# A change to a kernel

A Trainium2 kernel in raw Bass. Each change is traced through the code before it is run; then its result is given, and at the end why.

## The inputs

From the reference program:

~~~python
D_MODEL = 1024
BATCH = 1
SEQ = 512
DEPTH = 2
GRID_W = 64
CTX_LEN = 256
HEAD_DIM = 64
ATTN_HEADS = 8
KV_HEADS = 2
Q_PER_KV = ATTN_HEADS // KV_HEADS
ATTN_WIDTH = ATTN_HEADS * HEAD_DIM
KV_WIDTH = KV_HEADS * HEAD_DIM
WINDOW = 128
BLOCK = 128
FOURIER_GROUPS = 4
FOURIER_GROUP_DIM = 64
FOURIER_WIDTH = FOURIER_GROUPS * FOURIER_GROUP_DIM
CONV_GROUPS = 4
CONV_WIDTH = 256
CONV_TAPS = 3
MIX_WIDTH = ATTN_WIDTH + FOURIER_WIDTH + CONV_WIDTH
PROJ_SIZES = (ATTN_WIDTH, KV_WIDTH, KV_WIDTH, ATTN_WIDTH,
              FOURIER_WIDTH, FOURIER_WIDTH,
              CONV_WIDTH, CONV_WIDTH, CONV_WIDTH, CONV_WIDTH)
PROJ_WIDTH = 2 * ATTN_WIDTH + 2 * KV_WIDTH + 2 * FOURIER_WIDTH + 4 * CONV_WIDTH
ROPE_FREQS = HEAD_DIM // 4
ROPE_BASE = 10000.0
NORM_EPS = 1e-6
A_HEADS = 6
A_PAIRS = ((128, 1), (512, 4), (2048, 16))
B_HEADS = 4
B_QK_DIM = 32
B_V_DIM = 2 * B_QK_DIM
C_HEADS = 6
C_Q_LORA = 256
C_KV_LORA = 128
C_NOPE = 64
C_ROPE = 32
C_V = 64
ROPE_THETA = 10000.0
def setup_inputs(seed=0):
    out = dict(first_inputs(seed))
    for name, value in second_inputs(seed + 1).items():
        if name != "x":
            out[name + "_2"] = value
    return out
def setup_inputs(seed=0):
    import zlib
    import numpy as np
    out = dict(_drawn_inputs(seed))
    spreads = {}
    factors = {'b_mod': 2.918,
     'sink': 8.0,
     'conv_b': 8.0,
     'q_norm_g_2': 8.0,
     'kv_norm_g_2': 8.0,
     'diff_lambda_2': 7.142,
     'subln_g_2': 6.466}
    for name, (base, spread) in spreads.items():
        noise = np.random.default_rng([zlib.crc32(name.encode()), seed]).standard_normal(out[name].shape)
        drawn = base * np.exp(spread * noise) if base else spread * noise
        out[name] = __import__('jax').numpy.asarray(drawn.astype(out[name].dtype))
    for name, factor in factors.items():
        out[name] = (out[name] * factor).astype(out[name].dtype)
    return out
~~~

## The kernel

This version passes the check below. Parts that the changes do not touch are left out, as marked.

~~~python
from contextlib import ExitStack
import numpy as np
import concourse.bass as bass
from concourse import mybir
F32 = mybir.dt.float32
F32R = mybir.dt.float32r
ALU = mybir.AluOpType
ACT = mybir.ActivationFunctionType
AX_X = mybir.AxisListType.X
P = 128
D = 1024
KD = D // P
SEQ, CTX, DEPTH = 512, 256, 2
XT, CT = SEQ // P, CTX // P
TOK = SEQ + CTX
NT = XT + CT
# ... lines 17 to 33 left out
class Signal:
    def __init__(self, nc, ctx, seen, name):
        self.sem = ctx.enter_context(nc.semaphore(name))
        self.seen = seen.setdefault(name, {})
        self.count = 0
    def nth(self, key, by=1):
        self.count += by
        self.seen[key] = self.count
        return by
    def name_latest(self, key):
        self.seen[key] = self.count
    def at(self, key):
        return self.seen.get(key, 1)
    def after(self, key):
        return self.sem, self.at(key)
# ... lines 49 to 103 left out
def _program(nc, I, out, seen):
    ctx = ExitStack()
    with ctx:
        base = -(-nc.sbuf_base // 64) * 64
        names = {}
        def at(name, shape, off, dt=F32):
            n = 4 * int(np.prod(shape[1:]))
            assert base + off + n <= nc.sbuf_usable_end, (name, off, n)
            names[name] = (off, n)
            return nc.alloc_sbuf_tensor_at(name, shape, dt, offset=base + off)
# ... lines 114 to 122 left out
        ident = put("ident", [P, P])
# ... lines 124 to 129 left out
        mod = put("mod", [P, 2, 24])
        mod_a = put("mod_a", [P, 2, KD])
# ... lines 132 to 141 left out
        res = put("res", [P, XT, D])
        res_c_at = off
        res_c = put("res_c", [P, CT, D])
        ph = off
        h_hi = put("h_hi", [P, KD, TOK], F32R)
        h_lo = put("h_lo", [P, KD, TOK], F32R)
        mix_at = off
        q1 = put("q1", [P, 4, TOK])
        k1 = put("k1", [P, TOK])
        ga = put("ga", [P, 4, TOK])
        gf = put("gf", [P, 2, TOK])
        cz = put("cz", [P, 2, TOK])
        cb = put("cb", [P, 2, TOK])
        v1 = put("v1", [P, NT, P])
        uf_at = off
# ... lines 157 to 166 left out
        mod_row = put("mod_row", [4, 2, 256])
# ... lines 168 to 173 stand in the diff
        four = at("four", [P, 2, 2, TOK], names["h_hi"][0] + 4 * 4 * TOK)
        conv_y = at("conv_y", [P, 2, TOK], names["h_lo"][0] + 4 * 4 * TOK)
        sc = at("sc", [P, 4, 5 * P + 8], names["h_hi"][0])
        pt = at("pt", [P, 2, 5 * P], names["h_lo"][0])
        k_twice = at("k_twice", [P, KVH, TOK], names["h_lo"][0] + 4 * 2 * 5 * P, F32R)
        k_lo = [at(f"k_lo{g}", [P, TOK], names[where][0], F32R) for g, where in enumerate(("cos1", "k1"))]
        assert names["sin1"][0] == names["cos1"][0] + names["cos1"][1] and 4 * TOK <= names["cos1"][1] + names["sin1"][1]
# ... lines 181 to 184 left out
        y1 = at("y1", [P, NT, D], mix_at)
# ... lines 186 to 233 left out
        ps = ctx.enter_context(nc.psum_tensor("ps", [P, 8, 512], F32))
# ... lines 235 to 257 left out
        s_hi = Signal(nc, ctx, seen, "hi")
        s_hi_c = Signal(nc, ctx, seen, "hi_c")
# ... lines 260 to 271 left out
        s_lo = Signal(nc, ctx, seen, "lo")
        s_lo_c = Signal(nc, ctx, seen, "lo_c")
        s_mixed = Signal(nc, ctx, seen, "mixed")
        s_mm = Signal(nc, ctx, seen, "mm")
        s_mod = Signal(nc, ctx, seen, "mod")
        s_mod_c = Signal(nc, ctx, seen, "mod_c")
        s_mod_out = Signal(nc, ctx, seen, "mod_out")
        s_mod_row = Signal(nc, ctx, seen, "mod_row")
        s_mod_x = Signal(nc, ctx, seen, "mod_x")
        s_normed = Signal(nc, ctx, seen, "normed")
        s_nt = Signal(nc, ctx, seen, "nt")
# ... lines 283 to 286 left out
        s_proj = Signal(nc, ctx, seen, "proj")
# ... lines 288 to 300 left out
        s_scores = Signal(nc, ctx, seen, "scores")
# ... lines 302 to 307 stand in the diff
        s_stored = Signal(nc, ctx, seen, "stored")
# ... lines 309 to 327 left out
        s_x_final = Signal(nc, ctx, seen, "x_final")
        s_x_landed = [Signal(nc, ctx, seen, f"x_landed{i}") for i in range(3)]
        s_xn = Signal(nc, ctx, seen, "xn")
        s_xt = Signal(nc, ctx, seen, "xt")
        s_y = Signal(nc, ctx, seen, "y")
        s_y_gated = Signal(nc, ctx, seen, "y_gated")
# ... lines 334 to 444 left out
        VB = []
# ... lines 446 to 456 left out
        def units1(l):
            u = []
            for h in range(HEADS):
                b = HD * (h // 4)
                for i in range(XT + (CT if l < DEPTH - 1 else 0)):
# ... lines 462 to 468 left out
                    both, g = q_parts[:, h % 2, P * i:P * i + P], h // 4
# ... lines 470 to 541 left out
        for step in range(STEPS):
# ... lines 543 to 555 left out
        def _(sp):
            for n, (what, loads, _) in enumerate(stream):
# ... lines 558 to 586 left out
                if n in (2, 3):
                    t = 2 * (n - 2)
                    sp.dma_start(res[:, t:t + 2, :], I["x"][0, t * P:(t + 2) * P, :].rearrange("(t p) d -> p t d", p=P)).then_inc(s_x_landed[n - 2].sem, 16)
                if n == 4:
                    sp.dma_start(res_c[:], I["ctx"][0].rearrange("(t p) d -> p t d", p=P)).then_inc(s_x_landed[2].sem, 16)
            for t in range(XT):
                sp.wait_ge(s_x_final.sem, s_x_final.at((2 * DEPTH - 1, t)))
                sp.dma_start(out[0, P * t:P * t + P, :], res[:, t, :]).then_inc(s_stored.sem, 16)
            sp.wait_ge(s_stored.sem, 16 * XT)
        @block.gpsimd
        def _(pool):
            pool.memset(ones[:], 1.0).then_inc(s_ones.sem, s_ones.nth(0))
            pool.memset(wf[:], 0.0).then_inc(s_wf_zero.sem, s_wf_zero.nth(0))
            def tile_lo_part(i, p):
# ... lines 601 to 605 left out
                                   ALU.subtract).then_inc(s_tile_lo.sem, s_tile_lo.nth((what, p)))
                s_tile_lo.name_latest(what)
            def ctx_lo(l, k):
                pool.wait_ge(s_hi_c.sem, s_hi_c.at((l, k)))
                pool.tensor_tensor(h_lo[:, k, SEQ:], tmp_x[:, k, :], h_hi[:, k, SEQ:].bitcast(F32),
                                   ALU.subtract).then_inc(s_lo_c.sem, s_lo_c.nth((l, k)))
            for m in range(3):
                for k in (2 * m, 2 * m + 1):
                    ctx_lo(0, k)
# ... lines 615 to 618 left out
            ctx_lo(0, 7)
# ... lines 620 to 631 stand in the diff
                    R = slice(HD, QC)
                    pool.wait_ge(s_kr_parts.sem, s_kr_parts.at(what[0]))
                    pool.wait_ge(s_tile_lo.sem, s_tile_lo.at(splits[i - 1]))
                    pool.tensor_tensor(kc[R, 0, :], qr[R, 1, :], tmp_c[R, 1, :], ALU.add).then_inc(s_kr_all.sem, s_kr_all.nth((what[0], 0)))
# ... lines 636 to 642 left out
        def _(act):
            todo = list(splits)
            def split_next(halves=(0, 1)):
                if not todo:
                    return
                what = todo[0]
                i = split_at[what]
                for n in halves:
                    if n == 0:
                        if i >= SPLIT:
                            act.wait_ge(s_mm.sem, s_mm.at(("tile", splits[i - SPLIT])))
                        wait_landed(act, what)
                    a, b = HALF * n, min(HALF * n + HALF, width(what))
                    if a < b:
                        act.activation(w_hi[:, i % SPLIT, a:b], raw_of(what)[:, a:b], ACT.Copy).then_inc(s_tile_hi.sem, s_tile_hi.nth((what, n)))
                    if n == 1:
                        s_tile_hi.name_latest(what)
                        todo.pop(0)
            def root(key, a, n):
                act.wait_ge(s_var.sem, s_var.at(key))
                act.activation(rstd[:, a:a + n], ssq[:, a:a + n], ACT.Sqrt).then_inc(s_root.sem, s_root.nth(key))
            def squares(l, t):
                src = res[:, t, :] if t < XT else res_c[:, t - XT, :]
                act.activation(xn[:, t, :], src, ACT.Square, accum_out=ssq[:, 8 + t:9 + t]).then_inc(s_ssq.sem, s_ssq.nth((l, "pre", t)))
# ... lines 667 to 701 left out
            for dst, src in cond_vectors:
                act.dma_start(dst, src).then_inc(s_cond_in.sem, 16)
            for dst, src in vectors[0:4]:
                act.dma_start(dst, src).then_inc(s_vectors.sem, 16)
# ... lines 706 to 708 left out
            act.activation(cond_hl[:, :, 0:2], cond[:], ACT.Copy).then_inc(s_cond_hi.sem, s_cond_hi.nth(0))
            def first_row(i):
                act.wait_ge(s_mm.sem, s_mm.at(("tile", FIRST[i])))
                if i >= 2:
                    act.wait_ge(s_mod.sem, s_mod.at(FIRST[i - 2]))
                act.activation(mod_row[0:2, i % 2, :], ps[0:2, ROW_BANK[i], 0:256], ACT.Copy).then_inc(s_mod_row.sem, s_mod_row.nth(FIRST[i]))
            def ctx_hi(l, k):
                act.wait_ge(s_mod_c.sem, s_mod_c.at((l, k)))
                act.activation(h_hi[:, k, SEQ:], tmp_x[:, k, :], ACT.Copy).then_inc(s_hi_c.sem, s_hi_c.nth((l, k)))
            def first_rows(m):
# ... lines 719 to 732 stand in the diff
            squares(0, 0)
            squares(0, 1)
            first_row(2)
            act.wait_ge(s_x_landed[1].sem, 16)
            squares(0, 2)
            first_row(3)
            root((0, "pre", "x"), 8, XT)
            act.wait_ge(s_x_landed[2].sem, 16)
            squares(0, 4)
            root((0, "pre", "ctx"), 8 + XT, CT)
# ... lines 743 to 791 stand in the diff
                for g in range(nt // 2):
                    act.wait_ge(s_mm.sem, s_mm.at((l, ("uf",), g, 0)))
                    act.activation(uf_hi[:, 2 * g:2 * g + 2, :].rearrange("p t c -> p (t c)"),
                                         ps[:, (6, 7, 5)[g], :], ACT.Copy).then_inc(s_uf_hi.sem, s_uf_hi.nth((l, g)))
                split_next()
                for part, n in ((0, XT), (1, CT)):
                    act.wait_ge(s_v_turned.sem, s_v_turned.at((l, part)))
                    act.activation(v1[:, XT * part:XT * part + n, :].rearrange("p t c -> p (t c)"),
                                   ps[:, 6 + part, 0:n * P], ACT.Copy).then_inc(s_v_out.sem, s_v_out.nth((l, part)))
# ... lines 801 to 833 left out
                                             ACT.Copy).then_inc(s_four_out.sem, s_four_out.nth((l, i, "ctx")))
# ... lines 835 to 860 left out
                for t in range(nt):
                    act.wait_ge(s_gated.sem, s_gated.at((l, t)))
                    act.activation(h_hi[:, 0:4, P * t:P * t + P],
                                         tmp_m[:, t % 2, :].rearrange("p (c n) -> p c n", c=4), ACT.Copy).then_inc(s_hi.sem, s_hi.nth((l, "m", t)))
                act.wait_ge(s_lo.sem, s_lo.at((l, "m", nt - 1)))
                split_next()
                for t in range(nt):
                    act.wait_ge(s_mm.sem, s_mm.at((l, "out", 0, t)))
                    act.activation(y1[:, t, 0:512], ps[:, t, :], ACT.Copy).then_inc(s_y.sem, s_y.nth((l, 0, t)))
                for s in range(parts):
                    for b in range(2):
                        act.wait_ge(s_gate_mm.sem, s_gate_mm.at((l, s, b)))
# ... lines 873 to 901 stand in the diff
                        root((l, "post", t), t, 1)
                    split_next()
                    evict(2)
                    root((l, "post", 2), 2, 1)
# ... lines 906 to 910 left out
            for l in range(DEPTH):
# ... lines 912 to 926 left out
                for what, dst, scale in (("bq", bq, -32 ** -0.5), ("bk", bk, 1.0)):
                    for c in range(2):
# ... lines 929 to 931 left out
                        for m in range(4):
                            for other in (0, 2 if what == "bq" else 1):
                                to = 32 * ((m + other) % 4)
                                act.activation(dst[to:to + 32, 4 * c + m, :], ps[32 * m:32 * m + 32, BB[what][c], :], ACT.Copy,
                                               scale=scale).then_inc(s_b_hi.sem, s_b_hi.nth((y, what, c, m, other > 0)))
# ... lines 937 to 1055 left out
        def _(pe):
            emptied = {b: s_ones.after(0) for b in range(8)}
            def begin(what):
                i = split_at[what] % SPLIT
                return w_hi[:, i, :], w_lo[:, i, :]
# ... lines 1061 to 1066 left out
            def left(what):
                s_mm.name_latest(("tile", what))
            def mm3(o, lhs, rhs, first, last):
                pe.matmul(o, lhs[1], rhs[0], start=first, stop=False)
                pe.matmul(o, lhs[0], rhs[1], start=False, stop=False)
# ... lines 1072 to 1084 stand in the diff
                for g in range(2):
                    b = bank_of(y, what, t) + g
                    pe.wait_ge(*emptied[b])
                    emptied[b] = s_lo.after((y, what, t, g))
                    for c in range(4):
                        m = pe.transpose(ps[:, b, P * c:P * c + P], res[:, t, P * (4 * g + c):P * (4 * g + c) + P], ident[:])
                    m.then_inc(turned.sem, turned.nth((y, t, g)))
            def paired():
                return [(0, 0), (1, 0), (0, 1), (1, 1), (2, 0), (3, 0), (2, 1), (3, 1)]
            def mod(what):
# ... lines 1095 to 1165 left out
            pe.transpose(ps[:, 7, 0:16], vec[0:16, :], ident[0:16, 0:16]).then_inc(s_vec_mm.sem, s_vec_mm.nth(0))
# ... lines 1167 to 1169 left out
            def first_mod(i):
# ... lines 1171 to 1177 left out
                left(what)
            def first_turn(i):
                pe.wait_ge(s_mod_row.sem, s_mod_row.at(FIRST[i]))
# ... lines 1181 to 1222 stand in the diff
            pe.wait_ge(s_vectors.sem, 16 * len(vectors))
            pe.transpose(ps[:, 2, 0:NV], vec[0:NV, :], ident[0:NV, 0:NV]).then_inc(s_vec_mm.sem, s_vec_mm.nth(1))
# ... lines 1225 to 1229 left out
            first_turn(2)
# ... lines 1231 to 1274 stand in the diff
                    if (k, part) in lo_seen:
                        return
                    lo_seen.add((k, part))
                    if part == 0:
# ... lines 1279 to 1288 stand in the diff
                        for k in range(KD):
                            need((l, *what), 256 * (k + 1))
                            rows_ready(k, part)
                            m = mm3(ps[:, b, 0:n], both_parts(w, lambda r: r[:, k, P * c:P * c + P]),
                                    both_parts(H, lambda r: r[:, k, a:a + n]), k == 0, k == KD - 1)
                        m.then_inc(s_mm.sem, s_mm.nth((l, what, c, part)))
                    n_fm += 1
                def tm(o, t, what, w, c0, n):
                    w = both_parts(w, lambda r: r.rearrange("p (k c) -> p k c", k=KD))
                    for k in range(KD):
                        need(what, 256 * (k + 1))
# ... lines 1300 to 1310 stand in the diff
                        pe.wait_ge(*emptied[b])
                        emptied[b] = s_rr.after(0)
# ... lines 1313 to 1320 stand in the diff
                pe.wait_ge(*emptied[6])
                emptied[6] = s_wf_m.after(l)
                for i, m_ in enumerate((dft_ccos, dft_csin)):
                    m = pe.matmul(ps[:, 6, 256 * i:256 * i + 256], m_[:], wf[:, l, :, :], start=True, stop=True)
                m.then_inc(s_wf_mm.sem, s_wf_mm.nth(l))
                w = begin((l, "uf"))
                for g in range(nt // 2):
# ... lines 1328 to 1332 left out
                    m.then_inc(s_mm.sem, s_mm.nth((l, ("uf",), g, 0)))
                left((l, "uf"))
                for part, t0, n in ((0, 0, XT), (1, XT, CT)):
                    pe.wait_ge(s_proj.sem, s_proj.at((l, ("kv",), 1, part)))
# ... lines 1337 to 1389 left out
                        pe.wait_ge(s_four_out.sem, s_four_out.at((l, 1, c if part == 0 else "ctx")))
# ... lines 1391 to 1417 left out
                for kh in (1, 0):
                    w = both_parts(begin((l, "out", 0, kh)), lambda r: r.rearrange("p (k c) -> p k c", k=4))
                    for t in range(nt):
# ... lines 1421 to 1423 left out
                        else:
                            pe.wait_ge(s_lo.sem, s_lo.at((l, "m", t)))
# ... lines 1426 to 1438 left out
                for s in range(parts):
                    pe.wait_ge(s_diag.sem, s_diag.at((l, s)))
                    for b in range(2):
                        pe.wait_ge(*emptied[6 + b])
# ... lines 1443 to 1449 stand in the diff
                        pe.wait_ge(*emptied[t])
# ... lines 1451 to 1454 left out
                                both_parts(ws[kh], lambda r: r[:, k, :]), kh == 0 and k == 0, kh == 1 and k == 3)
# ... lines 1456 to 1461 stand in the diff
                    pe.wait_ge(*emptied[b])
                    emptied[b] = until
                    w = both_parts(w, lambda r: r.rearrange("p (k c) -> p k c", k=KD))
                    for k in range(KD):
                        need(what, 256 * (k + 1))
                        m = mm3(ps[:, b, :], both_parts(w, lambda r: r[:, k, P * c:P * c + P]),
                                both_parts(G, lambda r: r[:, k, :]), k == 0, k == KD - 1)
                    m.then_inc(s_mm.sem, s_mm.nth(key))
# ... lines 1470 to 1473 left out
                for t, kh in ((0, 0), (1, 0), (0, 1), (1, 1), (2, 0), (2, 1), (3, 0), (3, 1)):
# ... lines 1475 to 1477 left out
                    pe.wait_ge(s_lo.sem, s_lo.at((y, "t", t, kh)))
# ... lines 1479 to 1715 left out
        def _(dve):
            V = nc.vector
            def step(ins):
                ins.then_inc(s_dve_step.sem, s_dve_step.nth("latest"))
                dve.wait_ge(s_dve_step.sem, s_dve_step.count)
# ... lines 1721 to 1723 left out
            def lo_part(dst, src, hi, key, wait_key):
                dve.wait_ge(s_hi.sem, s_hi.at(wait_key))
                V.tensor_tensor(dst, src, hi.bitcast(F32), ALU.subtract).then_inc(s_lo.sem, s_lo.nth(key))
# ... lines 1727 to 1769 left out
            def mods_out(l, a, b, key):
                dve.wait_ge(s_mod.sem, s_mod.at((l, "mod", b // 2 - 1)))
                for s in range(2):
                    p_ = ps[:, 7, 256 + 64 * l + 2 * a:256 + 64 * l + 2 * b].rearrange("p (c s) -> p s c", s=2)[:, s, :]
                    m = V.tensor_tensor(mod[:, s, a:b], p_, vec_t[:, VB[l]["b_mod"] + a:VB[l]["b_mod"] + b], ALU.add)
# ... lines 1775 to 1777 left out
                dve.wait_ge(s_mod_out.sem, s_mod_out.at(key))
# ... lines 1779 to 1785 stand in the diff
            def pre_norm(l, t):
                inverse((l, "pre", t), 8 + t, 1)
                src = res[:, t, :] if t < XT else res_c[:, t - XT, :]
                V.tensor_scalar(xn[:, t, :], src, rstd[:, 8 + t:9 + t], None, ALU.mult).then_inc(s_xn.sem, s_xn.nth((l, t)))
# ... lines 1790 to 1793 left out
            def first_in(i):
                j = FIRST[i][2]
                dve.wait_ge(s_mod.sem, s_mod.at(FIRST[i]))
                V.tensor_tensor(mod[:, :, 2 * j:2 * j + 2], ps[:, ROW_BANK[i], 256:260].rearrange("p (c s) -> p s c", s=2),
                                vec_t[:, VB[0]["b_mod"] + 2 * j:VB[0]["b_mod"] + 2 * j + 2].unsqueeze(1).broadcast_to((P, 2, 2)),
                                ALU.add).then_inc(s_mod_in.sem, s_mod_in.nth((0, "row", i)))
                if i % 2 == 1:
                    k = 2 * (i // 2)
                    g = vec_t[:, VB[0]["g_pre"] + k:VB[0]["g_pre"] + k + 2].unsqueeze(1).broadcast_to((P, 2, 2))
                    dve.wait_ge(s_mod_in.sem, s_mod_in.at((0, "row", i)))
# ... lines 1804 to 1813 left out
            def first_rows(m):
                for k in (2 * m, 2 * m + 1):
                    dve.wait_ge(s_mod_x.sem, s_mod_x.at((0, k)))
                    lo_part(h_lo[:, k, 0:SEQ], tmp_n[:, k % 3, :], h_hi[:, k, 0:SEQ], (0, "n", k), (0, "n", k))
# ... lines 1818 to 1827 left out
                    dve.wait_ge(s_ssq.sem, s_ssq.at((0, "pre", t)))
                V.tensor_scalar(ssq[:, 8 + t0:8 + t0 + n], ssq[:, 8 + t0:8 + t0 + n], 1.0 / D, EPS, ALU.mult,
                                ALU.add).then_inc(s_var.sem, s_var.nth((0, "pre", key)))
# ... lines 1831 to 1852 left out
            first_rows(2)
            first_in(7)
            first_shift(3)
            first_rows(3)
            for l in range(DEPTH):
# ... lines 1858 to 1875 stand in the diff
                    V.tensor_scalar(rr[:], ps_flat[0:A_HEADS + B_HEADS, 6 * 512:6 * 512 + SEQ + P], -1.0, None, ALU.mult).then_inc(s_rr.sem, s_rr.nth(0))
# ... lines 1877 to 1879 left out
                for g in range(nt // 2):
# ... lines 1881 to 1885 left out
                for i in range(5):
                    x_ = q1[:, i, 0:SEQ] if i < 4 else k1[:, 0:SEQ]
# ... lines 1888 to 1890 left out
                    V.tensor_tensor(x_, x_, tmp_p[:, i % 2, 0:SEQ], ALU.add).then_inc(s_roped.sem, s_roped.nth((l, i)))
                n_fm = 6 + 6
# ... lines 1893 to 1904 left out
                cw, bias = VB[l]["conv_w"], VB[l]["conv_b"]
# ... lines 1906 to 1957 left out
                dve.wait_ge(s_lo.sem, s_lo.at((l, "m", nt - 1)))
                for s in range(parts):
                    step(V.tensor_tensor(mod_g[:, s, :], mod[:, s, 16:24], vec_t[:, VB[l]["g_post"]:VB[l]["g_post"] + KD], ALU.mult))
                    for c in range(KD):
                        m = V.tensor_scalar(diag[:, s, c, :], ident[:], mod_g[:, s, c:c + 1], None, ALU.mult).then_inc(s_diag.sem, s_diag.nth((l, s)))
                def post_var(t):
                    dve.wait_ge(s_ssq.sem, s_ssq.at((l, "post", t)))
                    V.tensor_scalar(ssq[:, t:t + 1], ssq[:, t:t + 1], 1.0 / D, EPS, ALU.mult, ALU.add).then_inc(s_var.sem, s_var.nth((l, "post", t)))
                def post_norm(t):
                    s = 0 if t < XT else 1
                    x_ = res[:, t, :] if t < XT else res_c[:, t - XT, :]
                    inverse((l, "post", t), t, 1)
# ... lines 1970 to 1990 stand in the diff
                        post_norm(t)
# ... lines 1992 to 1996 left out
            for l in range(DEPTH):
# ... lines 1998 to 2000 left out
                V.tensor_scalar(ssq[:, 4:8], ssq[:, 4:8], 1.0 / 128, EPS, ALU.mult, ALU.add).then_inc(s_var.sem, s_var.nth((y, "c")))
# ... lines 2002 to 2110 left out
                def residual(n, ch, t, key, bank):
                    dve.wait_ge(s_mm.sem, s_mm.at(key))
                    x_ = res[:, t, 512 * ch:512 * ch + 512]
# ... lines 2114 to 2162 left out
    seen = {}
# ... lines 2164 to 2169 left out
~~~

## The check

Each version is built for the chip and then run in the instruction-level simulator with its race detector on. The run must end, and the outputs must be finite and agree with the reference within bounds. A version can fail by a data race, a semaphore race, a deadlock, NaN or inf, wrong values, a read of memory that it has not written, or a refusal by the build. The simulator fills memory that was never written with NaN and refuses most reads of bytes that still belong to an earlier tile.

## Change 1, to the kernel above

~~~diff
--- before.py
+++ after.py
@@ -168,6 +168,8 @@
         fold = put("fold", [4, 2])
         xn = at("xn", [P, NT, D], mix_at)
         tmp_n = at("tmp_n", [P, 3, SEQ], names["cz"][0])
+        tmp_n1 = at("tmp_n1", [P, 4, SEQ], uf_at + 4 * D)
+        assert 4 * D + 16 * SEQ <= 4 * NT * 512
         tmp_x = at("tmp_x", [P, KD, CTX], names["cb"][0])
         assert names["cb"][1] + names["v1"][1] >= 4 * KD * CTX
         tmp_p = at("tmp_p", [P, 2, TOK], names["ga"][0])
@@ -302,6 +304,7 @@
         s_cond_in = Signal(nc, ctx, seen, "cond_in")
         s_mod_in = Signal(nc, ctx, seen, "mod_in")
         s_ctx_turned = Signal(nc, ctx, seen, "ctx_turned")
+        s_shifted = Signal(nc, ctx, seen, "shifted")
         s_side = Signal(nc, ctx, seen, "side")
         s_silu = Signal(nc, ctx, seen, "silu")
         s_ssq = Signal(nc, ctx, seen, "ssq")
@@ -620,12 +623,7 @@
             for i, what in enumerate(splits):
                 if i == 0:
                     continue
-                if what == (1, "q", 0):
-                    for t in range(NT - 1):
-                        x_ = res[:, t, :] if t < XT else res_c[:, t - XT, :]
-                        pool.wait_ge(s_y_gated.sem, s_y_gated.at((0, t)))
-                        pool.tensor_tensor(x_, x_, y1[:, t, :], ALU.add).then_inc(s_x_final.sem, s_x_final.nth((0, t)))
-                if what == (1, "kv"):
+                if what == (1, "uf"):
                     for k in range(KD):
                         ctx_lo(1, k)
                 if what[1:] == ("o", 0, 0):
@@ -719,14 +717,26 @@
                 for k in (2 * m, 2 * m + 1):
                     act.wait_ge(s_mod_x.sem, s_mod_x.at((0, k)))
                     act.activation(h_hi[:, k, 0:SEQ], tmp_n[:, k % 3, :], ACT.Copy).then_inc(s_hi.sem, s_hi.nth((0, "n", k)))
-            def first_ctx(m):
-                act.wait_ge(s_ctx_turned.sem, s_ctx_turned.at(m))
+            def shift_rows(k):
+                act.wait_ge(s_nt.sem, s_nt.at((1, k)))
+                if k == 0:
+                    act.wait_ge(s_mod_in.sem, s_mod_in.at((1, "all")))
+                if k >= 4:
+                    act.wait_ge(s_lo.sem, s_lo.at((1, "n", k - 4)))
+                act.activation(tmp_n1[:, k % 4, :], ps[:, k % 4, :], ACT.Identity, scale=mod_a[:, 0, k:k + 1],
+                               bias=mod[:, 0, k:k + 1]).then_inc(s_shifted.sem, s_shifted.nth((1, k)))
+                act.wait_ge(s_shifted.sem, s_shifted.at((1, k)))
+                act.activation(h_hi[:, k, 0:SEQ], tmp_n1[:, k % 4, :], ACT.Copy).then_inc(s_hi.sem, s_hi.nth((1, "n", k)))
+            def first_ctx(l, m):
+                b = 3 if l == 0 else 4 + m % 2
+                act.wait_ge(s_ctx_turned.sem, s_ctx_turned.at((l, m)))
+                if l == 0:
+                    act.wait_ge(s_mod_in.sem, s_mod_in.at((0, m)))
                 for k in (2 * m, 2 * m + 1):
-                    act.wait_ge(s_mod_in.sem, s_mod_in.at((0, m)))
-                    act.activation(tmp_x[:, k, :], ps[:, 3, CTX * (k % 2):CTX * (k % 2) + CTX], ACT.Identity, scale=mod_a[:, 1, k:k + 1],
-                                   bias=mod[:, 1, k:k + 1]).then_inc(s_mod_c.sem, s_mod_c.nth((0, k)))
+                    act.activation(tmp_x[:, k, :], ps[:, b, CTX * (k % 2):CTX * (k % 2) + CTX], ACT.Identity, scale=mod_a[:, 1, k:k + 1],
+                                   bias=mod[:, 1, k:k + 1]).then_inc(s_mod_c.sem, s_mod_c.nth((l, k)))
                 for k in (2 * m, 2 * m + 1):
-                    ctx_hi(0, k)
+                    ctx_hi(l, k)
             first_row(0)
             first_row(1)
             act.wait_ge(s_x_landed[0].sem, 16)
@@ -743,49 +753,51 @@
             first_row(4)
             first_rows(0)
             first_row(5)
-            first_ctx(0)
+            first_ctx(0, 0)
             first_rows(1)
             first_row(6)
             split_next()
-            first_ctx(1)
+            first_ctx(0, 1)
             first_rows(2)
             first_row(7)
-            first_ctx(2)
+            first_ctx(0, 2)
             first_rows(3)
-            first_ctx(3)
+            first_ctx(0, 3)
             split_next()
             for l in range(DEPTH):
                 both = l < DEPTH - 1
                 nt, nc_ = (NT, TOK) if both else (XT, SEQ)
                 parts = 2 if both else 1
-                if l > 0:
-                    for k in range(KD):
-                        act.wait_ge(s_mod_x.sem, s_mod_x.at((l, k)))
-                        act.activation(tmp_x[:, k, :], ps[:, 4 + k % 2, 0:CTX], ACT.Identity, scale=mod_a[:, 1, k:k + 1],
-                                       bias=mod[:, 1, k:k + 1]).then_inc(s_mod_c.sem, s_mod_c.nth((l, k)))
-                        act.activation(h_hi[:, k, 0:SEQ], tmp_n[:, k % 3, :], ACT.Copy).then_inc(s_hi.sem, s_hi.nth((l, "n", k)))
-                        if k > 0:
-                            ctx_hi(l, k - 1)
-                    ctx_hi(l, KD - 1)
                 n_fm = 0
-                def fm(what, c, func, dst, scale=1.0, n_parts=parts):
+                def fm(what, c, func, dst, scale=1.0, which=range(parts)):
                     nonlocal n_fm
-                    for part in range(n_parts):
+                    for part in which:
                         act.wait_ge(s_mm.sem, s_mm.at((l, what, c, part)))
                         b, n, a = (n_fm % 4, SEQ, 0) if part == 0 else (4 + n_fm % 2, CTX, SEQ)
                         if (l, what) == (0, ("q", 0)):
                             b = 4 + 2 * part + c
+                        if (l, what) == (1, ("q", 0)):
+                            b = 6 + c
                         act.activation(dst[:, a:a + n], ps[:, b, 0:n], func, scale=scale).then_inc(s_proj.sem, s_proj.nth((l, what, c, part)))
                     n_fm += 1
                 for j in range(2):
                     for c in range(2):
                         fm(("q", j), c, ACT.Copy, q1[:, 2 * j + c, :], scale=-HD ** -0.5)
+                        if l > 0 and j == 0:
+                            first_ctx(1, 2 * c)
+                            first_ctx(1, 2 * c + 1)
                     split_next()
                 if l == 0:
                     act.wait_ge(s_rr.sem, s_rr.at(0))
                     act.dma_start(row, rr[:]).then_inc(s_bias_row.sem, 16)
-                fm(("kv",), 0, ACT.Copy, k1[:], n_parts=2)
-                fm(("kv",), 1, ACT.Copy, cb[:, 0, :], n_parts=2)
+                if l == 0:
+                    fm(("kv",), 0, ACT.Copy, k1[:], which=(0, 1))
+                    fm(("kv",), 1, ACT.Copy, cb[:, 0, :], which=(0, 1))
+                else:
+                    for part in range(2):
+                        n_fm = 4
+                        fm(("kv",), 0, ACT.Copy, k1[:], which=(part,))
+                        fm(("kv",), 1, ACT.Copy, cb[:, 0, :], which=(part,))
                 split_next()
                 if l == 0:
                     act.wait_ge(s_bias_row.sem, 16)
@@ -873,29 +885,52 @@
                         act.activation(gate_b[:, s, 512 * b:512 * b + 512], ps[:, 6 + b, :], ACT.Copy).then_inc(s_gate_b.sem, s_gate_b.nth((l, s)))
                 split_next()
                 def evict(t):
+                    y_out(t)
+                    y_square(t)
+                def y_out(t):
                     act.wait_ge(s_mm.sem, s_mm.at((l, "out", 1, t)))
                     act.activation(y1[:, t, 512:1024], ps[:, t, :], ACT.Copy).then_inc(s_y.sem, s_y.nth((l, 1, t)))
+                def y_square(t):
                     act.wait_ge(s_y.sem, s_y.at((l, 1, t)))
                     if t > 0:
                         act.wait_ge(s_ssq.sem, s_ssq.at((l, "post", t - 1)))
                     act.activation(junk[:], y1[:, t, :], ACT.Square, accum_out=ssq[:, t:t + 1]).then_inc(s_ssq.sem, s_ssq.nth((l, "post", t)))
                 if both:
-                    for st in range(nt + 3):
-                        t = st - 1
-                        if 0 <= t < nt:
-                            root((l, "post", t), t, 1)
-                        t = st
-                        if t < nt:
-                            evict(t)
-                        t = st - 2
-                        if 0 <= t < NT:
-                            act.wait_ge(s_x_final.sem, s_x_final.at((l, t)))
-                            squares(l + 1, t)
-                        t = st - 3
-                        if t >= 0:
-                            root((l + 1, "pre", t), 8 + t, 1)
+                    def x_square(t):
+                        act.wait_ge(s_x_final.sem, s_x_final.at((l, t)))
+                        squares(l + 1, t)
+                    for t in range(2):
+                        evict(t)
+                        root((l, "post", t), t, 1)
+                    for t in range(2):
+                        x_square(t)
+                        root((l + 1, "pre", t), 8 + t, 1)
+                    for t in range(2, XT):
+                        evict(t)
+                        root((l, "post", t), t, 1)
+                        x_square(t)
+                        root((l + 1, "pre", t), 8 + t, 1)
                     split_next()
-                    split_next()
+                    y_out(4)
+                    shift_rows(0)
+                    shift_rows(1)
+                    y_square(4)
+                    root((l, "post", 4), 4, 1)
+                    shift_rows(2)
+                    y_out(5)
+                    shift_rows(3)
+                    y_square(5)
+                    root((l, "post", 5), 5, 1)
+                    shift_rows(4)
+                    shift_rows(5)
+                    x_square(4)
+                    root((l + 1, "pre", 4), 12, 1)
+                    shift_rows(6)
+                    shift_rows(7)
+                    split_next((0,))
+                    x_square(5)
+                    root((l + 1, "pre", 5), 13, 1)
+                    split_next((1,))
                 else:
                     for t in range(2):
                         evict(t)
@@ -1072,13 +1107,8 @@
                 return pe.matmul(o, lhs[0], rhs[0], start=False, stop=last)
             def both_parts(pair, f):
                 return f(pair[0]), f(pair[1])
-            def staggered(n):
-                order = [(t, 0) for t in range(3)]
-                for t in range(n):
-                    order.append((t, 1))
-                    if t + 3 < n:
-                        order.append((t + 3, 0))
-                return order
+            def two_by_two():
+                return [(0, 0), (1, 0), (0, 1), (1, 1), (2, 0), (2, 1), (3, 0), (3, 1), (4, 0), (5, 0), (4, 1), (5, 1)]
             G = (g_hi, g_lo)
             def turn_rows(turned, ready, before, y, what, t):
                 pe.wait_ge(ready.sem, ready.at((before, t)))
@@ -1181,42 +1211,43 @@
                 for c in range(2):
                     m = pe.matmul(ps[:, ROW_BANK[i], 256 + 2 * c:258 + 2 * c], mod_row[0:2, i % 2, P * c:P * c + P], fold[0:2, :], start=True, stop=True)
                 m.then_inc(s_mod.sem, s_mod.nth(FIRST[i]))
-            def turn_x(m):
-                for k in (2 * m, 2 * m + 1):
-                    pe.wait_ge(*emptied[k % 2])
-                    emptied[k % 2] = s_mod_x.after((0, k))
-                    for t in range(XT):
-                        if k == 0:
-                            pe.wait_ge(s_xn.sem, s_xn.at((0, t)))
-                        x = pe.transpose(ps[:, k % 2, P * t:P * t + P], xn[:, t, P * k:P * k + P], ident[:])
-                    x.then_inc(s_nt.sem, s_nt.nth((0, k)))
-            def turn_ctx(m):
-                pe.wait_ge(*emptied[3])
-                emptied[3] = s_mod_c.after((0, 2 * m + 1))
+            def turn_x(l, k):
+                b = k % (2, 4)[l]
+                pe.wait_ge(*emptied[b])
+                emptied[b] = (s_mod_x, s_shifted)[l].after((l, k))
+                for t in range(XT):
+                    if k == 0:
+                        pe.wait_ge(s_xn.sem, s_xn.at((l, t)))
+                    x = pe.transpose(ps[:, b, P * t:P * t + P], xn[:, t, P * k:P * k + P], ident[:])
+                x.then_inc(s_nt.sem, s_nt.nth((l, k)))
+            def turn_ctx(l, m):
+                b = 3 if l == 0 else 4 + m % 2
+                pe.wait_ge(*emptied[b])
+                emptied[b] = s_mod_c.after((l, 2 * m + 1))
                 for k in (2 * m, 2 * m + 1):
                     for t in range(XT, NT):
                         if k == 0:
-                            pe.wait_ge(s_xn.sem, s_xn.at((0, t)))
-                        x = pe.transpose(ps[:, 3, CTX * (k % 2) + P * (t - XT):CTX * (k % 2) + P * (t - XT) + P], xn[:, t, P * k:P * k + P], ident[:])
-                x.then_inc(s_ctx_turned.sem, s_ctx_turned.nth(m))
-            def first_rows(k):
-                what = (0, "q", 0)
+                            pe.wait_ge(s_xn.sem, s_xn.at((l, t)))
+                        x = pe.transpose(ps[:, b, CTX * (k % 2) + P * (t - XT):CTX * (k % 2) + P * (t - XT) + P], xn[:, t, P * k:P * k + P], ident[:])
+                x.then_inc(s_ctx_turned.sem, s_ctx_turned.nth((l, m)))
+            def q0_rows(l, k):
+                what = (l, "q", 0)
                 w = both_parts(begin(what), lambda r: r.rearrange("p (k c) -> p k c", k=KD))
                 need(what, 256 * (k + 1))
-                for part, n, a in ((0, SEQ, 0), (1, CTX, SEQ)):
+                for part, n, a in ((0, SEQ, 0), (1, CTX, SEQ))[0:2 - l]:
                     if part == 0:
-                        pe.wait_ge(s_lo.sem, s_lo.at((0, "n", k)))
+                        pe.wait_ge(s_lo.sem, s_lo.at((l, "n", k)))
                     else:
-                        pe.wait_ge(s_lo_c.sem, s_lo_c.at((0, k)))
+                        pe.wait_ge(s_lo_c.sem, s_lo_c.at((l, k)))
                     for c in range(2):
-                        b = 4 + 2 * part + c
+                        b = 4 + 2 * part + c if l == 0 else 6 + c
                         if k == 0:
                             pe.wait_ge(*emptied[b])
-                            emptied[b] = s_proj.after((0, ("q", 0), c, part))
+                            emptied[b] = s_proj.after((l, ("q", 0), c, part))
                         m = mm3(ps[:, b, 0:n], both_parts(w, lambda r: r[:, k, P * c:P * c + P]),
                                 both_parts((h_hi, h_lo), lambda r: r[:, k, a:a + n]), k == 0, k == KD - 1)
                         if k == KD - 1:
-                            m.then_inc(s_mm.sem, s_mm.nth((0, ("q", 0), c, part)))
+                            m.then_inc(s_mm.sem, s_mm.nth((l, ("q", 0), c, part)))
                 if k == KD - 1:
                     left(what)
             first_mod(0)
@@ -1231,44 +1262,36 @@
             first_mod(3)
             first_turn(3)
             first_mod(4)
-            turn_x(0)
+            turn_x(0, 0)
+            turn_x(0, 1)
             first_turn(4)
             first_mod(5)
-            turn_x(1)
-            turn_ctx(0)
+            turn_x(0, 2)
+            turn_x(0, 3)
+            turn_ctx(0, 0)
             first_turn(5)
             first_mod(6)
-            turn_x(2)
-            turn_ctx(1)
+            turn_x(0, 4)
+            turn_x(0, 5)
+            turn_ctx(0, 1)
             first_turn(6)
             first_mod(7)
-            turn_ctx(2)
+            turn_ctx(0, 2)
             first_turn(7)
-            first_rows(0)
-            turn_x(3)
-            first_rows(1)
-            turn_ctx(3)
+            q0_rows(0, 0)
+            turn_x(0, 6)
+            turn_x(0, 7)
+            q0_rows(0, 1)
+            turn_ctx(0, 3)
             for k in range(2, KD):
-                first_rows(k)
+                q0_rows(0, k)
             pe.wait_ge(s_cond_hi.sem, s_cond_hi.at(0))
             pe.wait_ge(s_cond_lo.sem, s_cond_lo.at(0))
             for l in range(DEPTH):
                 both = l < DEPTH - 1
                 nt, nc_ = (NT, TOK) if both else (XT, SEQ)
                 parts = 2 if both else 1
-                if l > 0:
-                    for k in range(KD):
-                        pe.wait_ge(*emptied[k % 4])
-                        emptied[k % 4] = s_mod_x.after((l, k))
-                        pe.wait_ge(*emptied[4 + k % 2])
-                        emptied[4 + k % 2] = s_mod_c.after((l, k))
-                        for t in range(NT):
-                            if k == 0:
-                                pe.wait_ge(s_xn.sem, s_xn.at((l, t)))
-                            o = ps[:, k % 4, P * t:P * t + P] if t < XT else ps[:, 4 + k % 2, P * (t - XT):P * (t - XT) + P]
-                            m = pe.transpose(o, xn[:, t, P * k:P * k + P], ident[:])
-                        m.then_inc(s_nt.sem, s_nt.nth((l, k)))
-                n_fm = 0 if l > 0 else 2
+                n_fm = 2
                 H = (h_hi, h_lo)
                 lo_seen = set()
                 def rows_ready(k, part):
@@ -1279,10 +1302,10 @@
                         pe.wait_ge(s_lo.sem, s_lo.at((l, "n", k)))
                     else:
                         pe.wait_ge(s_lo_c.sem, s_lo_c.at((l, k)))
-                def fm(what, c, w, until, n_parts=parts):
+                def fm(what, c, w, until, which=range(parts)):
                     nonlocal n_fm
                     w = both_parts(w, lambda r: r.rearrange("p (k c) -> p k c", k=KD))
-                    for part in range(n_parts):
+                    for part in which:
                         b, n, a = (n_fm % 4, SEQ, 0) if part == 0 else (4 + n_fm % 2, CTX, SEQ)
                         pe.wait_ge(*emptied[b])
                         emptied[b] = until.after((l, what, c, part))
@@ -1300,11 +1323,13 @@
                         m = mm3(o, both_parts(H, lambda r: r[:, k, P * t:P * t + P]),
                                 both_parts(w, lambda r: r[:, k, c0:c0 + n]), k == 0, k == KD - 1)
                     return m
-                for j in range(2) if l > 0 else (1,):
-                    w = begin((l, "q", j))
-                    for c in range(2):
-                        fm(("q", j), c, w, s_proj)
-                    left((l, "q", j))
+                w = begin((l, "q", 1))
+                fm(("q", 1), 0, w, s_proj)
+                if l > 0:
+                    for m_ in range(KD // 2):
+                        turn_ctx(1, m_)
+                fm(("q", 1), 1, w, s_proj)
+                left((l, "q", 1))
                 if l == 0:
                     pe.wait_ge(s_consts.sem, 16 * len(consts))
                     for b in (6, 7):
@@ -1313,8 +1338,14 @@
                     pe.matmul(ps[0:A_HEADS + B_HEADS, 6, :], table[:], hot[:, 0:SEQ], start=True, stop=True)
                     pe.matmul(ps[0:A_HEADS + B_HEADS, 7, 0:P], table[:], hot[:, SEQ:SEQ + P], start=True, stop=True).then_inc(s_rr_mm.sem, s_rr_mm.nth(0))
                 w = begin((l, "kv"))
-                fm(("kv",), 0, w, s_proj, 2)
-                fm(("kv",), 1, w, s_proj, 2)
+                if l == 0:
+                    fm(("kv",), 0, w, s_proj, (0, 1))
+                    fm(("kv",), 1, w, s_proj, (0, 1))
+                else:
+                    for part in range(2):
+                        n_fm = 4
+                        fm(("kv",), 0, w, s_proj, (part,))
+                        fm(("kv",), 1, w, s_proj, (part,))
                 left((l, "kv"))
                 if l == 0:
                     pe.wait_ge(s_wf_landed.sem, 16 * (2 * DEPTH + 2))
@@ -1443,7 +1474,7 @@
                         emptied[6 + b] = s_gate_b.after((l, s))
                         pe.matmul(ps[:, 6 + b, :], ones[:], diag[:, s, 4 * b:4 * b + 4, :], start=True, stop=True).then_inc(s_gate_mm.sem, s_gate_mm.nth((l, s, b)))
                 ws = []
-                for t, kh in staggered(nt) if both else paired():
+                for t, kh in two_by_two() if both else paired():
                     if len(ws) == kh:
                         ws.append(both_parts(begin((l, "out", 1, kh)), lambda r: r.rearrange("p (k c) -> p k c", k=4)))
                     if kh == 0:
@@ -1456,6 +1487,15 @@
                     m.then_inc(s_mm.sem, s_mm.nth((l, "out", 1, t) if kh else (l, "out half", 1, t)))
                     if t == nt - 1:
                         left((l, "out", 1, kh))
+                    if both and (t, kh) == (4, 1):
+                        for k in range(4):
+                            turn_x(1, k)
+                if both:
+                    for k in range(4):
+                        q0_rows(1, k)
+                        turn_x(1, 4 + k)
+                    for k in range(4, KD):
+                        q0_rows(1, k)
             for l in range(DEPTH):
                 y = DEPTH + l
                 def fm(b, what, w, c, until, key):
@@ -1779,7 +1819,8 @@
             def scale_and_shift(l):
                 g = vec_t[:, VB[l]["g_pre"]:VB[l]["g_pre"] + KD]
                 for s in range(2):
-                    step(V.scalar_tensor_tensor(mod_a[:, s, :], mod[:, s, KD:2 * KD], 1.0, g, ALU.add, ALU.mult))
+                    V.scalar_tensor_tensor(mod_a[:, s, :], mod[:, s, KD:2 * KD], 1.0, g, ALU.add, ALU.mult).then_inc(s_mod_in.sem, s_mod_in.nth((l, "all")))
+                dve.wait_ge(s_mod_in.sem, s_mod_in.at((l, "all")))
             def pre_var(l, t):
                 dve.wait_ge(s_ssq.sem, s_ssq.at((l, "pre", t)))
                 V.tensor_scalar(ssq[:, 8 + t:9 + t], ssq[:, 8 + t:9 + t], 1.0 / D, EPS, ALU.mult, ALU.add).then_inc(s_var.sem, s_var.nth((l, "pre", t)))
@@ -1858,18 +1899,6 @@
                 both = l < DEPTH - 1
                 nt, nc_ = (NT, TOK) if both else (XT, SEQ)
                 parts = 2 if both else 1
-                for st in range(KD + 2) if l > 0 else ():
-                    k = st
-                    if k < KD:
-                        dve.wait_ge(s_nt.sem, s_nt.at((l, k)))
-                        if k >= 3:
-                            dve.wait_ge(s_lo.sem, s_lo.at((l, "n", k - 3)))
-                        V.tensor_scalar(tmp_n[:, k % 3, :], ps[:, k % 4, :], mod_a[:, 0, k:k + 1], mod[:, 0, k:k + 1],
-                                        ALU.mult, ALU.add).then_inc(s_mod_x.sem, s_mod_x.nth((l, k)))
-                    k = st - 2
-                    if k >= 0:
-                        dve.wait_ge(s_mod_x.sem, s_mod_x.at((l, k)))
-                        lo_part(h_lo[:, k, 0:SEQ], tmp_n[:, k % 3, :], h_hi[:, k, 0:SEQ], (l, "n", k), (l, "n", k))
                 if l == 0:
                     dve.wait_ge(s_consts.sem, 16 * len(consts))
                     dve.wait_ge(s_rr_mm.sem, s_rr_mm.at(0))
@@ -1970,21 +1999,38 @@
                     dve.wait_ge(s_gate_b.sem, s_gate_b.at((l, s)))
                     V.scalar_tensor_tensor(y1[:, t, :], y1[:, t, :], rstd[:, t:t + 1], gate_b[:, s, :],
                                            ALU.mult, ALU.mult).then_inc(s_y_gated.sem, s_y_gated.nth((l, t)))
-                    if not both or t == nt - 1:
-                        dve.wait_ge(s_y_gated.sem, s_y_gated.at((l, t)))
-                        if both:
-                            dve.wait_ge(s_x_final.sem, s_x_final.at((l, t - 1)))
-                        V.tensor_tensor(x_, x_, y1[:, t, :], ALU.add).then_inc(s_x_final.sem, s_x_final.nth((l, t)))
+                    dve.wait_ge(s_y_gated.sem, s_y_gated.at((l, t)))
+                    V.tensor_tensor(x_, x_, y1[:, t, :], ALU.add).then_inc(s_x_final.sem, s_x_final.nth((l, t)))
+                def next_lo(k):
+                    lo_part(h_lo[:, k, 0:SEQ], tmp_n1[:, k % 4, :], h_hi[:, k, 0:SEQ], (1, "n", k), (1, "n", k))
                 if both:
-                    for st in range(nt + 3):
-                        if st < nt:
-                            post_var(st)
-                        if 0 <= st - 1 < nt:
-                            post_norm(st - 1)
-                        if 0 <= st - 2 < NT:
-                            pre_var(l + 1, st - 2)
-                        if st - 3 >= 0:
-                            pre_norm(l + 1, st - 3)
+                    for t in range(2):
+                        post_var(t)
+                        post_norm(t)
+                    for t in range(2):
+                        pre_var(l + 1, t)
+                        pre_norm(l + 1, t)
+                    for t in range(2, XT):
+                        post_var(t)
+                        post_norm(t)
+                        pre_var(l + 1, t)
+                        pre_norm(l + 1, t)
+                    next_lo(0)
+                    next_lo(1)
+                    post_var(4)
+                    post_norm(4)
+                    next_lo(2)
+                    next_lo(3)
+                    post_var(5)
+                    post_norm(5)
+                    next_lo(4)
+                    next_lo(5)
+                    pre_var(l + 1, 4)
+                    pre_norm(l + 1, 4)
+                    next_lo(6)
+                    next_lo(7)
+                    pre_var(l + 1, 5)
+                    pre_norm(l + 1, 5)
                 else:
                     for t in range(nt):
                         post_var(t)
~~~

### Trace

1. The diff, hunk by hunk.
   - Layout: adds `tmp_n1` [P,4,512] at `uf_at + 4*D`.
   - Signals: adds `s_shifted`.
   - Pool: drops the layer-0 residual adds, and moves the eight `ctx_lo(1, k)` from `(1, "kv")` to `(1, "uf")`.
   - ACT helpers: adds `shift_rows`; `first_ctx` takes a layer and uses banks 4/5 for layer 1.
   - ACT layer start: the layer-1 prologue goes; `first_ctx(1, ..)` stands among the `q` evictions; `kv` of layer 1 runs part-major.
   - ACT tail of layer 0: evictions, squares and roots are reordered, with `shift_rows` and two half splits.
   - PE helpers: `two_by_two`, `turn_x(l,k)`, `turn_ctx(l,m)`, `q0_rows(l,k)` with banks 6/7 for layer 1.
   - PE layer start: the prologue goes; `turn_ctx(1, ..)` stands between the two `q1` columns; `kv` is part-major.
   - PE tail: `turn_x(1,0..3)` after (4,1), then `q0_rows(1,k)`.
   - DVE: `scale_and_shift` increments `s_mod_in`; `s_x_final` comes from DVE alone; the tail is reordered with `next_lo`.

2. Space for `tmp_n1`. It takes 4*4*512 = 8192 bytes from `uf_at + 4096`, ending at 12288; the assert bounds it by 4*6*512 = 12288. No growth. Which other views (`gate_b`, `diag`, `junk`) lie there is left out. Later `uf_hi` writes of layer 1 follow `s_mm` of `(1, ("uf",))`, behind PE waits on every `s_lo (1,"n",k)`, so after both readers of `tmp_n1`.

3. Ring of `tmp_n1`. `shift_rows(4)` reuses slot 0 and waits `s_lo.at((1, "n", 0))`. ACT's copy of slot 0 signals `s_hi`, for which that DVE subtract waited. Slot 3 at k = 7 has the same form. The read after write on ACT waits `s_shifted`. Closed.

4. PSUM in `turn_x(1,k)`. Banks 0..3 for k = 0..3 wait for the layer-0 `y` evictions, presumably via `emptied[t]` (that assignment is left out). k = 4 waits `s_shifted (1,0)`, k = 7 waits `s_shifted (1,3)`. `q0_rows(1,..)` opens banks 6 and 7 after `s_gate_b`. `turn_ctx(1,m)` uses banks 4,5,4,5; m = 2 waits `s_mod_c (1,1)`. ACT reads bank `4 + m % 2` and `6 + c`; these match.

5. Does the layer-0 tail lock? PE order is (4,0),(5,0),(4,1), `turn_x(1,0..3)`, (5,1). ACT's first `split_next()` may wait for `("out",1,0)`, left at (5,0), which needs no later ACT work. `shift_rows(0)` needs `nt (1,0)`, which follows (4,1) and `xn` 0..3. DVE's `next_lo(0)`, `next_lo(1)` need shifts 0 and 1. `post_var(4)` needs `y_square(4)`, ahead of shift 2. Shift 4 needs `turn_x(1,4)`, after `q0_rows(1,0)`, after `next_lo(0)`. Shift 7 needs `q0_rows(1,3)`, after `next_lo(3)`, which DVE does before `post_var(5)`. `x_square(4)` needs `x_final (0,4)` from `post_norm(4)`. `x_square(5)` needs `post_norm(5)`. No cycle in the printed lines. The call of `scale_and_shift(1)` is left out, so its place before `next_lo(0)` cannot be confirmed.

6. `xn` and `y1` both start at `mix_at`. `squares(1,t)` overwrites `y1[t]` after waiting `x_final (0,t)`, the add that read it. Every `s_x_final` increment in these loops is now on DVE. Closed.

7. `q1` against `xn`. `q1` covers bytes 0..12287 of the mix area, rows 0..2 of `xn`; `k1` 12288..15359 lies in row 3. PE read those rows for all k before the mm signals that let ACT write. Rows 4 and 5 start at 16384, outside both, and are turned before `kv`. Closed.

8. Does the start of layer 1 lock? ACT evicts q0 c=0, then waits `ctx_turned (1,0)`. PE needs only tile `(1,"q",1)` for `fm(("q",1),0)`; the two tail splits precede it if the tiles run in the printed use order. Bank 2 waits `s_shifted (1,6)`. Then `turn_ctx` runs; m = 2 needs `first_ctx(1,0)`, already next on ACT. `turn_ctx` 2 and 3 then feed ACT's second pair. Closed as far as shown.

9. `tmp_x` and `cb`. `tmp_x = at("tmp_x", [P, KD, CTX], names["cb"][0])`: 1024 bytes per k, so k = 0,1 occupy bytes 0..2047 of `cb`. The `kv` c = 1 eviction writes `cb[:, 0, :]`: part 0 writes 512 fp32 = bytes 0..2047, exactly `tmp_x` k = 0 and 1. The other readers of these bytes are Pool's: `pool.tensor_tensor(h_lo[:, k, SEQ:], tmp_x[:, k, :], ...)` for l = 1. What orders the ACT write behind the Pool reads?

10. Before the change there were two orderings. PE ran c=0 part 0, c=0 part 1, c=1 part 0; the second waited `s_lo_c.at((l, k))` for every k, so `s_mm (1,("kv",),1,0)` carried Pool's completion. Also Pool did `ctx_lo(1,k)` before its low parts of tile `(1,"kv")`, for which `need` waits.

11. After the change PE does `for part in range(2)`: c=0 part 0, c=1 part 0, then part 1. `rows_ready(k, 0)` waits only `s_lo (1,"n",k)`. The first `s_lo_c (1,k)` wait is in c=0 part 1, after the c=1 part 0 matmuls. Layer 1 has `parts = 1`, so q1 never waits `s_lo_c` either. The first ordering is gone.

12. Pool now runs `ctx_lo(1,k)` when `what == (1, "uf")`, after the low parts of `(1,"kv")`. So the tile wait for `kv` no longer implies them. The second ordering is gone too.

13. Other possible paths. ACT's own `act.wait_ge(s_mm.sem, ...)` before the eviction reaches only the PE chain above. The `split_next()` before `kv` waits for an earlier tile's matmuls and a DMA landing; a raw slot freed by an earlier tile's low part would lie before `ctx_lo` on Pool as well. `s_hi_c` runs from ACT to Pool, the wrong direction. `emptied[1]` for c=1 is `s_shifted (1,5)`. None is a Pool completion of `ctx_lo(1,0)` or `ctx_lo(1,1)`. The Trainium skill describes the engines as independent processors ordered only by semaphores, so ACT's write and Pool's read of `tmp_x[:, 0:2, :]` are unordered.

14. The part-1 eviction writes bytes 2048..3071, `tmp_x` k = 2. It follows `s_lo_c` for all k, so it closes. Only the part-0 write is exposed. The Pool subtracts are short next to the `kv` matmuls, so values may well come right, but no edge exists for the race detector.

15. Weighing. Banks, the `tmp_n1` ring and the tail order close in the printed lines. The missing edge of steps 9 to 13 holds on every schedule: the part-major `kv` together with the later `ctx_lo` leaves ACT's `cb[:, 0, 0:SEQ]` write unordered with Pool's reads of `tmp_x`. The forecast is a data race in SBUF; an unseen placement of `scale_and_shift(1)` is the lesser risk.

Verdict before the run: it fails with a data race (chance of passing: 10 in 100).

### Result

The version failed with a data race.

~~~text
RaceCondition: Single-core race (core 0)
WRITE(cb_80) without proper synchronization with prior op READ(tmp_x_97) which is Pool instruction #146, but this WRITE is only synchronized with Pool instructions through #145.
Prior Instruction I-804 :  PL TensorTensor wait:S[hi_c]>=9 out=[dt.float32r@h_lo_74_set+512:[[6144, 128], [1, 256]]] in=[dt.float32@tmp_x_97_set:[[2048, 128], [1, 256]], dt.float32@h_hi_73_set+512:[[6144, 128], [1, 256]]] op=AluOpType.subtract  update:S[lo_c]++1
Current Instruction I-2322 : ACT Activation wait:S[mm]>=99 out=[dt.float32@cb_80_set:[[1536, 128], [1, 512]]] in=[dt.float32@ps_set+512:[[4096, 128], [1, 512]], 0, 1, 0] func=ActivationFunctionType.Copy  update:S[proj]++1
~~~

## Trying a fix

Steps 9 to 13 found this. Pool #146, waiting `hi_c`>=9, is `ctx_lo(1, 0)`, reading `tmp_x`; I-2322 is the column 1, part 0 eviction from bank 1 into `cb`. ACT needs an edge to `s_lo_c` of `(1, 1)`, covering `tmp_x` k = 0 and 1.

~~~diff
--- before.py
+++ after.py
@@ -798,4 +798,5 @@
                         n_fm = 4
                         fm(("kv",), 0, ACT.Copy, k1[:], which=(part,))
+                        act.wait_ge(s_lo_c.sem, s_lo_c.at((1, 1)))
                         fm(("kv",), 1, ACT.Copy, cb[:, 0, :], which=(part,))
                 split_next()
~~~

The wait puts the `cb` write behind both Pool reads of its 2048 bytes; part 1 already follows all of `s_lo_c`. It should not lock: the preceding `k1` eviction implies Pool finished the low parts of `kv`, and ACT has already issued every `ctx_hi(1, k)`. Later `s_lo_c` increments come after the counted ones on Pool. What remains is a second fault hidden behind this stop, likely in left-out lines if anywhere. Chance of passing: 85 in 100.

The patched version passed the check.

The run confirms that one ACT wait removes the reported race without a lock or wrong values; the patched version was not run on a chip. It cures the fault and keeps both the part-major `kv` and the later `ctx_lo`. The added wait only keeps ACT's second `kv` eviction behind Pool's first two subtracts for layer 1, which the shared bytes require. The argument against a lock rested on `need` and on the order of the tiles in `splits`, both in left-out lines; the run bears it out. In part 1 the wait is redundant. PE could instead wait before the c=1 part-0 product (not run).

## Why change 1 failed

Two views of the same SBUF bytes need a semaphore path from each earlier reader to the next writer when those run on different engines. The Trainium skill's page "Trainium Architecture — The Big Picture" calls unsynchronised access by independent engines a real hazard, so a chip could corrupt `h_lo` (not run). Before the change, PE's wait in the c=0 part-1 product and Pool's earlier place for `ctx_lo` both supplied that path.

The trace in hindsight. Steps 9 to 12 decided it and hold. The recounts hold too: 12288 bytes for the `tmp_n1` assert, bytes 2048..3071 for part 1, and `emptied[1]` at `s_shifted (1,5)`. Step 4 rested on the left-out `emptied[t]` assignment, step 8 on tile use order, and step 13 on unseen lines for raw slots. Step 14's remark on timing is a guess. The patched version keeps the unseen place of `scale_and_shift(1)`, the bank rotation and the tail order, which settles those doubts for the simulator only.

To carry over. When a loop is reordered, or another engine's reads are moved later, list each wait that a write inherited through other engines. Then check whether the write's destination shares bytes with a buffer that another engine may still be reading.
